# A change to a kernel

A Trainium2 kernel in raw Bass. Each change is traced through the code before it is run; then its result is given, and at the end why.

## The inputs

From the reference program:

~~~python
D_MODEL = 1024
BATCH = 1
SEQ = 512
DEPTH = 1
CHUNK = 64
N_LEFT_CHUNKS = 8
BAND = (N_LEFT_CHUNKS + 1) * CHUNK
A_HEADS = 8
A_HEAD_DIM = 64
A_WIDTH = A_HEADS * A_HEAD_DIM
REL_CLIP = 256
B_HEADS = 8
B_HEAD_DIM = 64
B_WIDTH = B_HEADS * B_HEAD_DIM
IDX_HEADS = 8
IDX_DIM = 32
TOPK_MAX = 256
Q_BLOCK = 128
ROPE_THETA = 500000.0
ROT_DIM_B = B_HEAD_DIM // 4
ROT_DIM_IDX = IDX_DIM // 4
EPS = 1e-6
NEG = -1e30
SPLIT_SIZES = (
    A_WIDTH, A_WIDTH, A_WIDTH, A_WIDTH,
    B_WIDTH, B_HEAD_DIM, B_HEAD_DIM, B_WIDTH,
    IDX_HEADS * IDX_DIM, IDX_DIM, IDX_HEADS,
    D_MODEL, D_MODEL,
)
IN_WIDTH = sum(SPLIT_SIZES)
DEPTH_2 = 2
N_MIXERS = 2
N_A_LAYERS = (DEPTH_2 + 1) // 2
N_B_LAYERS = DEPTH_2 // 2
HG_HEADS = 6
HG_KDIM = 128
HG_VDIM = 128
HG_CHUNK = 64
HG_F = HG_HEADS * HG_KDIM
HG_V = HG_HEADS * HG_VDIM
MLA_HEADS = 6
MLA_Q_LORA = 384
MLA_KV_LORA = 256
MLA_NOPE = 128
MLA_ROPE = 64
MLA_QK = MLA_NOPE + MLA_ROPE
MLA_VDIM = 128
ROPE_THETA_2 = 10000.0
MIX_W = 768
def setup_inputs(seed=0):
    out = dict(first_inputs(seed))
    for name, value in second_inputs(seed + 1).items():
        if name != "x":
            out[name + "_2"] = value
    return out
def setup_inputs(seed=0):
    import zlib
    import numpy as np
    out = dict(_drawn_inputs(seed))
    spreads = {}
    factors = {'norm_gain': 3.452,
     'b_merge': 8.0,
     'rel_bias': 5.569,
     'mix_norm_g_2': 3.402,
     'ffn_norm_g_2': 2.84,
     'mem_norm_g_2': 8.0,
     'mem_q_norm_g_2': 8.0,
     'mem_k_norm_g_2': 8.0,
     'conv_b_2': 2.913,
     'hg_lb_logits_2': 2.902,
     'hg_out_norm_g_2': 4.622,
     'mla_qa_norm_g_2': 8.0,
     'mla_kva_norm_g_2': 8.0,
     'mla_q_norm_g_2': 8.0,
     'mla_k_norm_g_2': 8.0}
    for name, (base, spread) in spreads.items():
        noise = np.random.default_rng([zlib.crc32(name.encode()), seed]).standard_normal(out[name].shape)
        drawn = base * np.exp(spread * noise) if base else spread * noise
        out[name] = __import__('jax').numpy.asarray(drawn.astype(out[name].dtype))
    for name, factor in factors.items():
        out[name] = (out[name] * factor).astype(out[name].dtype)
    return out
~~~

## The kernel

This version passes the check below. Parts that the changes do not touch are left out, as marked.

~~~python
import itertools
from contextlib import ExitStack
import numpy as np
import concourse.bass as bass
from concourse import mybir
F32 = mybir.dt.float32
F32R = mybir.dt.float32r
I32 = mybir.dt.int32
I8 = mybir.dt.int8
ALU = mybir.AluOpType
ACT = mybir.ActivationFunctionType
P = 128
TOK = 512
NT = TOK // P
D = 1024
KD = D // P
# ... lines 17 to 22 left out
DH = 64
NHEAD = 8
# ... lines 25 to 31 left out
RING = 4
SPLIT = 2
# ... lines 34 to 46 left out
        self.slabs, self.banks, self.kts, self.empties = slabs, banks, kts, empties
        self.done = slabs[-1] + 1
# ... lines 49 to 51 left out
    jobs, emptied, place, before, n, u, at_ = {}, [], [], [], 0, 0, 0
# ... lines 53 to 135 left out
JOBS, EMPTIED, PLACE, BEFORE, NSLAB = plan_stream()
NSLAB += SPLIT
HALVED = [1] + list(range(JOBS["mk01"].slabs[0], JOBS["qm00"].slabs[0] + 1)) + [JOBS["wo02"].slabs[0]]
# ... lines 139 to 157 left out
HEADS, GROUPS = plan_heads()
def spread_of(name):
    return HEADS[name][0] - 2 * (name[:2] in ("ho", "kn"))
def rooted(q):
    return q - (q > 5)
SCALED = [f"{g}{k}" for g in ("ga", "gb", "za", "zb") for k in range(KD if g[0] == "z" else 4)]
# ... lines 164 to 169 stand in the diff
WO0 = [6, 7, 0, 1, 2, 3, 4, 5]
_t1 = 6.28125
_t2 = float(np.round((2 * np.pi - _t1) * 2 ** 20) / 2 ** 20)
TURN = (_t1, _t2, float(2 * np.pi - _t1 - _t2))
HALFTURN = 3.1415925
ROUND = 12582912.0
def build(nc, stream, xt_in, memt_in, pars, convp, consts, rope_tabs, toep, masks8, resets, cz_in, pos_in, out):
    with ExitStack() as ctx:
        BASE = 16512
        KB = 1024
        def at(name, shape, kb, dt=F32):
            return nc.alloc_sbuf_tensor_at(name, shape, dt, offset=BASE + int(kb * KB))
        def bank(name):
            return ctx.enter_context(nc.psum_tensor(name, [P, TOK], F32))
        def sem(name):
            return ctx.enter_context(nc.semaphore(name))
# ... lines 186 to 188 left out
        RAW = at("RAW", [P, RING, SLAB], 48)
        WH = at("WH", [P, SPLIT, SLAB], 64, F32R)
        WL = at("WL", [P, SPLIT, SLAB], 72, F32R)
# ... lines 192 to 202 left out
        TMP = at("TMP", [P, 2, TOK], 110)
# ... lines 204 to 208 left out
        A0 = 115
        QA = at("QA", [P, 4, TOK], A0 + 0)
        KA = at("KA", [P, 4, TOK], A0 + 8)
        VA = at("VA", [P, NT, 512], A0 + 16)
        QB = at("QB", [P, 4, TOK], A0 + 24)
# ... lines 214 to 220 left out
        KBT = at("KBT", [P, TOK], A0 + 58)
        COSB = at("COSB", [P, TOK], A0 + 60)
        SINB = at("SINB", [P, TOK], A0 + 62)
        PT2 = at("PT2", [P, 2, TOK], A0 + 60)
        VB = at("VB", [P, NT, DH], A0 + 64)
# ... lines 226 to 233 stand in the diff
        YAL = at("YAL", [P, 4, TOK], A0 + 8, F32R)
        YBL = at("YBL", [P, 4, TOK], A0 + 16, F32R)
        YBH = at("YBH", [P, 4, TOK], A0 + 24, F32R)
        MH = at("MH", [P, KD, TOK], A0 + 32, F32R)
        ML = at("ML", [P, KD, TOK], A0 + 48, F32R)
# ... lines 239 to 246 left out
        YH = at("YH", [P, KD, TOK], A0 + 0, F32R)
        YL = at("YL", [P, KD, TOK], A0 + 16, F32R)
        HB = at("HB", [P, HG, TOK], A0 + 0)
# ... lines 250 to 291 left out
        YLM = at("YLM", [P, 2, TOK], A0 + 68, F32R)
# ... lines 293 to 295 left out
        HALF = [slice(0, DH), slice(DH, P)]
# ... lines 297 to 300 left out
        SC = [bank(f"SC{i}") for i in range(2)]
        TB = bank("TB")
        OB = bank("OB")
        DB = [DBS[:, i, :] for i in range(4)] + [TB[:, :]]
        RB = [TB, OB]
        RH = [RS, SB[:, 1, :]]
# ... lines 307 to 311 left out
        def square_at(idx):
            if idx < KN0:
                return SQ[:, idx % 2, :]
            return (SQ[:, 0, :], SQ[:, 1, :], PB[:, 0, :], PB[:, 1, :])[(idx - KN0) % 4]
        GAIN2 = LBC[:, 8:16]
        GAINQK = LBC[:, 1:2]
# ... lines 318 to 323 stand in the diff
            c = COLS[name][0] + i
            return PAR[:, c:c + 1]
        raw_in = [sem(f"raw_in{i}") for i in range(RING)]
        hi_done = sem("hi_done")
        lo_done = sem("lo_done")
        hi_half = sem("hi_half")
# ... lines 330 to 332 left out
        dve_emptied = sem("dve_emptied")
# ... lines 334 to 365 left out
        qn_sum = sem("qn_sum")
        vb_turned = sem("vb_turned")
        acc_done = sem("acc_done")
        xh_done = sem("xh_done")
        xl_done = sem("xl_done")
        kb_high = sem("kb_high")
# ... lines 372 to 377 stand in the diff
        sum_made = sem("sum_made")
        x_back = sem("x_back")
        squared = sem("squared")
        scaled = sem("scaled")
        rot_done = sem("rot_done")
        turn_clear = sem("turn_clear")
        qb_turned = sem("qb_turned")
        roped = sem("roped")
# ... lines 386 to 456 left out
        def flipped(s):
            if s["kind"] == "m0":
                return TB[:, :].rearrange("p (e w) -> p e w", e=2), PT[:, 0, :].rearrange("p (e w) -> p e w", e=2)
            pt = (PT2 if s["kind"] in "ab" else PT3) if s["g"] // 2 % 2 else PT
            return DBS[:, 0:2, 0:s["w"]], pt[:, :, 0:s["w"]]
        def steps_a():
            for p in range(4):
                for i in range(NT):
                    for e in range(2):
# ... lines 466 to 472 stand in the diff
                                   kind="a", grp=p)
        def steps_b():
            for p in range(4):
                for i in range(NT):
                    for e in range(2):
                        r, h = slice(DH * e, DH * e + DH), 2 * p + e
                        w = P * (i + 1)
                        off = {1: 0, 2: 256, 3: 640}.get(i, 0)
                        q = QS[:, h, P * i:P * i + P]
                        yield dict(qk=[(q, KBH[:, 0:w]), (q, KBL[:, 0:w])], w=w,
                                   bias=CHB if i == 0 else MB[:, off:off + w],
                                   v=[VB[:, s, :] for s in range(i + 1)],
                                   bank=OUT2[p % 2], o=OUT2[p % 2][r, P * i:P * i + P], first=(i == 0 and e == 0), last=(i == NT - 1 and e == 1),
                                   kind="b", grp=p)
        def steps_m(l):
            for p in range(2):
                for i in range(NT):
                    for e in range(2):
                        r = slice(DH * e, DH * e + DH)
# ... lines 492 to 494 left out
                        qk = [(stack[:, P * i:P * i + P], k[:, h, :]) for k in k_parts]
                        yield dict(rq=RQM[:, c:c + 1], both=RQM[:, c - e:c - e + 2], qk=qk, w=MEM,
                                   bias=CZ[:, 0:MEM],
                                   v=[MVT[l][:, s, DH * h:DH * h + DH] for s in range(2)],
                                   bank=MOUT[l][p], o=MOUT[l][p][r, P * i:P * i + P], first=(i == 0 and e == 0), last=(i == NT - 1 and e == 1),
                                   kind=f"m{l}", grp=p)
        def steps_l():
            for j in range(0, MLH, 2):
                for i in range(NT):
                    for e in range(2):
# ... lines 505 to 507 left out
                        yield dict(rq=HR[:, GROUPS["qn"][0] % 2, c, :],
# ... lines 509 to 514 left out
                                   kind="l", grp=h)
# ... lines 516 to 524 left out
        for name, it in (("ab", list(steps_a()) + list(steps_b())), ("m0", list(steps_m(0))),
                         ("lm", list(steps_lm()))):
# ... lines 527 to 544 left out
        def _(sp):
# ... lines 546 to 551 left out
            for j in range(2, RING):
                sp.dma_start(RAW[:, j, :], stream[j]).then_inc(raw_in[j], 16)
            for i, t in enumerate((COSI, SINI, COSB, SINB)):
# ... lines 555 to 557 left out
            with sp.Fori(1, NSLAB // RING) as it:
                for j in range(RING):
                    sp.wait_ge(lo_done, it * RING + (j - RING + 1))
                    sp.dma_start(RAW[:, j, :], stream[bass.ds(it * RING + j, 1)].rearrange("o p n -> (o p) n")
                                 ).then_inc(raw_in[j], 16)
            for n in range(NSLAB // RING * RING, NSLAB):
                sp.wait_ge(lo_done, n - RING + 1)
                sp.dma_start(RAW[:, n % RING, :], stream[n]).then_inc(raw_in[n % RING], 16)
            for m in range(KD):
                sp.wait_ge(dve_emptied, EMPTIED[JOBS[f"dn1{m}"].banks[0]][1])
                sp.dma_start(out[m], X[:, m, :]).then_inc(out_done, 16)
            sp.wait_ge(out_done, 16 * KD)
        @block.gpsimd
        def _(pool):
            def low(j, n):
                s = j % SPLIT
                pool.wait_ge(hi_done, n + 1)
                nc.gpsimd.tensor_tensor(WL[:, s, :], RAW[:, j, :], WH[:, s, :].bitcast(F32),
# ... lines 576 to 581 stand in the diff
                    for j in range(RING):
                        low(j, it * RING + j)
                for n in range(b * RING, end):
                    low(n % RING, n)
            def low_in_halves(n):
                a, b = slice(0, SLAB // 2), slice(SLAB // 2, SLAB)
                pool.wait_ge(hi_half, HALVED.index(n) + 1)
                nc.gpsimd.tensor_tensor(WL[:, n % SPLIT, a], RAW[:, n % RING, a], WH[:, n % SPLIT, a].bitcast(F32),
                                        ALU.subtract).then_inc(lo_half, 1)
                pool.wait_ge(hi_done, n + 1)
# ... lines 592 to 601 stand in the diff
            lows(HALVED[-2] + 1, s0 + 1)
            pool.wait_ge(decays_ready, 1)
            pool.wait_ge(exp_done, segments["m0"][-1][1]["g"] + 1)
            for h in range(HG):
                b = HB[:, h, :]
                for l in range(8):
# ... lines 608 to 610 left out
                    elif h:
                        pool.wait_ge(lv_x, 9 * h - 2 * (l == 0))
                    if l < 7:
# ... lines 614 to 617 left out
                        nc.gpsimd.tensor_tensor(ev[:, :, 1, :], bv[:, :, 1, :], ref, ALU.subtract)
                        nc.gpsimd.tensor_tensor(ev[:, :, 0, :], ref, bv[:, :, 0, :], ALU.subtract).then_inc(lv_e, 1)
                    else:
                        bv = b.rearrange("p (n m) -> p n m", m=P)
                        nc.gpsimd.tensor_tensor(e.rearrange("p (n m) -> p n m", m=P),
                                                bv[:, :, P - 1:P].broadcast_to([P, NT, P]), bv, ALU.subtract).then_inc(lv_e, 1)
                    if h and l == 7:
                        low((s0 + h + 1) % RING, s0 + h + 1)
                    if h == 1 and l == 1:
                        pool.wait_ge(lv_w, 10)
                        low((s0 + 1) % RING, s0 + 1)
            n = JOBS["wo02"].slabs[0]
            low((n - 1) % RING, n - 1)
            low_in_halves(n)
            def rope_key_low(h):
                pool.wait_ge(kr_high, h + 1)
                nc.gpsimd.tensor_tensor(KRL[:, h, :], KRD[:, h, :], KRH[:, h, :].bitcast(F32), ALU.subtract).then_inc(kr_low, 1)
            lows(n + 1, JOBS["uqn0"].slabs[0])
# ... lines 636 to 644 left out
        def _(pe):
            mm = nc.tensor.matmul
            def wait_empty(u):
                if BEFORE[u] is not None:
                    who, c = EMPTIED[BEFORE[u]]
                    pe.wait_ge(act_emptied if who == "act" else dve_emptied, c)
# ... lines 651 to 653 left out
            def feature_tiles(name, hi, lo, n=TOK, xready=None, inputs=None):
# ... lines 655 to 658 left out
                for k in range(job.kts):
                    sl = job.slabs[k // 8]
                    s, c = sl % SPLIT, slice(P * (k % 8), P * (k % 8) + P)
                    if sl in HALVED and k % 8 == 0:
                        pe.wait_ge(lo_half, HALVED.index(sl) + 1)
                    elif k % 8 == 0 or sl in HALVED and k % 8 == 4:
                        pe.wait_ge(lo_done, sl + 1)
                    if xready is not None:
                        pe.wait_ge(xl_done, xready + k + 1)
# ... lines 668 to 678 left out
            def packed_tiles(name, operands, part=None):
# ... lines 680 to 683 left out
                for a, (hi, lo) in enumerate(operands):
                    wait_empty(job.banks[a])
# ... lines 686 to 700 left out
            def token_tiles(name, hi, lo, n, tiles=NT, xready=None, part=None):
                job = JOBS[name]
                per = job.kts // len(job.slabs)
                for j, sl in enumerate(job.slabs):
                    s = sl % SPLIT
                    for kk in range(per):
                        k = j * per + kk
                        if sl in HALVED and kk == 0:
                            pe.wait_ge(lo_half, HALVED.index(sl) + 1)
                        elif kk == (per // 2 if sl in HALVED else 0):
                            pe.wait_ge(lo_done, sl + 1)
                        if xready is not None:
                            pe.wait_ge(xl_done, xready + k + 1)
                        for t in range(tiles):
                            if k == 0:
                                wait_empty(job.banks[t])
# ... lines 717 to 737 left out
            def spread(o, src):
                for t in range(src.shape[-1] // P):
                    last = nc.tensor.transpose(o[:, P * t:P * t + P], src[:, P * t:P * t + P], IDENT)
# ... lines 741 to 753 left out
            def attention(seg, banks_read, beside=None, pieces=lambda k: 2 * (k >= 2), third=(), turned=()):
                n, twos, late = len(seg), seg[0][0]["kind"] == "a", seg[0][0]["kind"] == "m1"
                def values_of(pair):
                    pe.wait_ge(pt_done, pair[0]["g"] // 2 + 1)
                    if pair[0]["first"] and pair[1]["left"]:
                        pe.wait_ge(o_out, pair[1]["left"])
                    nv = len(pair[0]["v"])
                    _, pt = flipped(pair[0])
                    for t in range(nv):
                        for e, s in enumerate(pair):
# ... lines 764 to 767 left out
                for k in range(n + 3 + late):
                    if k < n:
                        pair = seg[k]
                        if pair[0]["scored"] and "rq" in pair[0]:
                            pe.wait_ge(score_read, pair[0]["scored"] - SCALED0)
                        elif pair[0]["scored"]:
# ... lines 774 to 779 stand in the diff
                        if pair[0]["kind"] == "m1":
                            pe.wait_ge(mk_low, 4)
                            pe.wait_ge(qm_low, 4)
                        if pair[0]["kind"] == "l" and pair[0]["first"]:
                            pe.wait_ge(kr_low, pair[1]["grp"] + 1)
                            pe.wait_ge(qr_low, pair[1]["grp"] + 1)
                        parts = range(len(pair[0]["qk"]))
                        for a, s in ([(a, s) for s in pair for a in parts] if pair[0]["kind"] == "m1" else itertools.product(parts, pair)):
                            last = mm(s["score"][:, 0:s["w"]], *s["qk"][a], start=(a == 0), stop=(a == len(s["qk"]) - 1))
                            if a == len(s["qk"]) - 1:
# ... lines 790 to 798 left out
                    if 2 <= k < n + 2:
                        pair = seg[k - 2]
                        if pair[0]["g"]:
                            pe.wait_ge(pt_done, pair[0]["g"] // 2)
                        tb, _ = flipped(pair[0])
                        for wait in turned if k == 2 else ():
                            pe.wait_ge(*wait)
                        for e, s in enumerate(pair):
# ... lines 807 to 810 left out
            def rotate(r, mat, src, ready):
                pe.wait_ge(*ready)
                if r >= 2:
                    pe.wait_ge(roped, r - 1 if r < 8 else r)
                mm(RB[r % 2 if r < 8 else 0][:, :], mat, src, start=True, stop=True).then_inc(rot_done, 1)
# ... lines 816 to 832 left out
            def head_spread(name, bank_=None):
# ... lines 834 to 839 left out
                src = HB[:, int(name[2]), :] if group[:2] == "ho" else RH[q % 2]
                if group == "mk":
                    c = slice(MEM * (q % 2), MEM * (q % 2) + MEM)
                    bank_, src = (SC[1], OB)[q // 2][:, c], RH[q // 2][:, c]
                spread(bank_ if bank_ is not None else (SC[1], OB)[q % 2], src[:, 0:n]).then_inc(hs_rb, 1)
# ... lines 845 to 850 left out
            for k, _ in enumerate(feature_tiles("iq1", xh, xl)):
                if k == 6:
# ... lines 853 to 857 left out
                    last.then_inc(vb_turned, 1)
            norm_spread(0)
            feature_job("ikb", xh, xl)
            pe.wait_ge(vb_turned, 2)
# ... lines 862 to 869 left out
            pe.wait_ge(roped, 4)
# ... lines 871 to 885 left out
            pe.wait_ge(*emptied("ka3", dve_emptied))
            pe.wait_ge(*emptied("va"))
# ... lines 888 to 985 left out
            first, second = (feature_tiles(f"wo0{k}", lambda j: YH[:, WO0[j], :],
# ... lines 987 to 1145 left out
            pe.wait_ge(roped, 12)
# ... lines 1147 to 1160 left out
        def _(act):
            A = nc.scalar.activation
            split_next = [0]
            def high(n, turn=0, turns=0):
                if n >= SPLIT:
                    act.wait_ge(slab_used, turn * turns + (n - SPLIT + 1))
                act.wait_ge(raw_in[n % RING], turn * (16 * turns // RING) + 16 * (n // RING + 1))
                if n in HALVED:
                    A(WH[:, n % SPLIT, 0:SLAB // 2], RAW[:, n % RING, 0:SLAB // 2], ACT.Copy).then_inc(hi_half, 1)
                    A(WH[:, n % SPLIT, SLAB // 2:], RAW[:, n % RING, SLAB // 2:], ACT.Copy).then_inc(hi_done, 1)
                else:
                    A(WH[:, n % SPLIT, :], RAW[:, n % RING, :], ACT.Copy).then_inc(hi_done, 1)
# ... lines 1173 to 1180 left out
            def job_ready(name):
                split_past(name)
                act.wait_ge(slab_used, JOBS[name].done)
# ... lines 1184 to 1186 left out
            def norm_squares(ni, src, ready, n=TOK, tiles=range(KD)):
                for k in tiles:
# ... lines 1189 to 1191 left out
                    A(SQ[:, k % 2, 0:n] if k else PB[:, 0, 0:n], src(k), ACT.Square).then_inc(sq_done, 1)
# ... lines 1193 to 1201 left out
            def late_tile(k, dk, b, gain, final=None):
# ... lines 1203 to 1209 left out
                A(flat(X[:, dk, :]), DB[b][:, :], ACT.Copy).then_inc(x_back, 1)
            def head_square(idx, src, n=TOK):
# ... lines 1212 to 1217 left out
                A(square_at(idx)[:, 0:n], src, ACT.Square).then_inc(hs_sq, 1)
# ... lines 1219 to 1227 left out
            def attention(seg, after=None, ending=None, outputs=False):
                n = len(seg)
                def high_out(pair):
                    for s in pair:
                        if s["last"]:
                            act.wait_ge(pv_done, s["g"] // 2 + 1)
                            A(YH1[:, s["grp"] + 6 * (s["kind"] == "m1"), :], s["bank"][:, :], ACT.Copy).then_inc(o_high, 1)
                for k in range(n + 1):
# ... lines 1236 to 1247 left out
                    if k >= 1:
# ... lines 1249 to 1254 left out
                        A(pt, tb, ACT.Copy).then_inc(pt_done, 1)
# ... lines 1256 to 1279 left out
            A(SQ[0:72, 1, :], DB[JOBS["vbiw"].bank()][0:72, :], ACT.Copy).then_inc(act_emptied, 1)
# ... lines 1281 to 1284 left out
            act.wait_ge(vb_turned, 1)
# ... lines 1286 to 1290 left out
            last.then_inc(vb_turned, 1)
# ... lines 1292 to 1294 left out
            for a in range(P // IDXD):
                A(IK[IDXD * a:IDXD * a + IDXD, :], both[DH:DH + IDXD, :], ACT.Copy)
            for half in HALF:
                last = A(KBT[half, :], both[0:DH, :], ACT.Copy)
# ... lines 1299 to 1302 left out
            for i in range(1, NT):
                w = P * (i + 1)
                for h in range(IDXH):
# ... lines 1306 to 1309 left out
                    n += 1
                    if n in (4, 8):
                        split_past(f"qa{n // 4 + 1}")
                    elif n % 4 == 0:
                        split_past(f"ka{n // 4 - 3}")
            act.wait_ge(roped, 4)
# ... lines 1316 to 1324 stand in the diff
                else:
                    split_past("va")
# ... lines 1327 to 1332 stand in the diff
                for to, at_ in ((DH * h, DH * h + 8), (DH * h + 8, DH * h)):
                    act.dma_start(QBT[to:to + 8, :, :], QB[at_:at_ + 8, :, :]).then_inc(qb_turned, 16)
            def scaled_evac(name, *args, **kw):
                split_past(name)
                act.wait_ge(xscaled, SCALED.index(name) + 1)
                evac(name, *args, **kw)
            def query_high(p):
                act.wait_ge(roped, 5 + p)
                for e, r in enumerate(HALF):
# ... lines 1342 to 1357 stand in the diff
            scaled_evac("za7", ZA[:, 7, :], ACT.Identity, bias=col("bm0", 7))
            act.wait_ge(act_emptied, EMPTIED[JOBS["za7"].banks[0]][1])
            act.wait_ge(pv_done, segments["ab"][-1][0]["g"] // 2 + 1)
            for a in range(2):
                act.dma_start(MRAW[a][:, :, :], memt_in[:, 4 * a:4 * a + 4, :]).then_inc(mem_in, 16)
# ... lines 1363 to 1392 left out
            def memory_squares(l):
                for k in range(2):
                    act.wait_ge(dve_emptied, EMPTIED[JOBS[f"mk{l}{k}"].banks[0]][1])
# ... lines 1396 to 1410 left out
            act.wait_ge(act_emptied, EMPTIED[JOBS["qm01"].banks[0]][1])
            for k in range(2):
                head_square(HEADS[f"qm0{k}"][1][0], QM[:, k, :])
            for k in range(HG):
# ... lines 1415 to 1422 left out
                if k in (1, 2):
                    A(QMS0[HALF[k - 1], k - 1:4:2, :], QM[HALF[k - 1], :, :], ACT.Copy).then_inc(qm0_high, 1)
                if k in (3, 4):
                    act.wait_ge(hs_done, HEADS["mk01"][0] + 1)
                    for half in (HALF[k - 3], HALF[4 - k]):
                        A(MKH0[half, k - 3:4:2, :], MKT[0][HALF[k - 3], :, :], ACT.Copy).then_inc(mk0_high, 1)
            for k in range(HG):
                if k == 4:
                    split_past("hq0")
                act.wait_ge(act_emptied, EMPTIED[JOBS[f"hf{k}"].banks[0]][1])
# ... lines 1433 to 1441 left out
            def next_slab(s):
# ... lines 1443 to 1447 left out
                if s["g"] % 2 and k == 3:
                    act.wait_ge(slab_used, JOBS["hv0"].done)
# ... lines 1450 to 1458 left out
            act.wait_ge(slab_used, JOBS["hv1"].done)
            values(1, (0, 1))
            act.wait_ge(act_emptied, EMPTIED[JOBS["hv1"].banks[1]][1])
# ... lines 1462 to 1464 left out
            def head_out(h):
                act.wait_ge(ho_mm, h + 1)
                A(HQ[:, h, :], OB[:, :], ACT.Copy).then_inc(ho_out, 1)
# ... lines 1468 to 1470 left out
            def square(use, src):
                if use >= 2:
                    act.wait_ge(hs_ss, HEADS[f"ho{use - 2}"][1][0] + 1)
                A(TMP[:, use % 2, :], src, ACT.Square).then_inc(hs_sq, 1)
            def output_high(h, bank_):
                act.wait_ge(out_made, h + 1)
                A(YH[:, h, :], bank_, ACT.Copy).then_inc(yh_made, 1)
# ... lines 1478 to 1515 left out
            def tail(l, ni):
# ... lines 1517 to 1522 left out
                with act.Fori(0, FF // 2) as it:
                    for jj in range(2):
# ... lines 1525 to 1533 left out
                        act.wait_ge(dve_emptied, it * 4 + (EMPTIED[u0 + 2 * jj][1]))
# ... lines 1535 to 1550 left out
            def evacuated(name, t=0):
                act.wait_ge(act_emptied, EMPTIED[JOBS[name].banks[t]][1])
# ... lines 1553 to 1646 left out
        def _(dve):
# ... lines 1648 to 1665 left out
            def first_scaled(name):
                dve.wait_ge(slab_used, JOBS[name].done)
                b = DB[JOBS[name].bank()]
                V.tensor_tensor(b, b, ROOT0[:, :], ALU.mult).then_inc(xscaled, 1)
            def first_out(name, dst, scale=1.0):
                dve.wait_ge(slab_used, JOBS[name].done)
                V.scalar_tensor_tensor(dst, DB[JOBS[name].bank()], scale, ROOT0[:, :], ALU.mult, ALU.mult).then_inc(dve_emptied, 1)
# ... lines 1673 to 1679 left out
            def rope(r, x, cos, sin, turned, ready):
                dve.wait_ge(*ready)
                if r:
                    dve.wait_ge(roped, r)
                link(V.tensor_tensor(TMP[:, 0, :], turned, sin, ALU.mult))
                link(V.tensor_tensor(x, x, cos, ALU.mult))
                V.tensor_tensor(x, x, TMP[:, 0, :], ALU.add).then_inc(roped, 1)
            def late_low(k, dk, b, gain, sums=((SC[1], SQ),)):
                dve.wait_ge(x_back, k + 1)
                V.scalar_tensor_tensor(flat(XL[:, dk, :]), DB[b], gain, flat(XH[:, dk, :]).bitcast(F32), ALU.mult, ALU.subtract
                                       ).then_inc(dve_emptied, 1)
# ... lines 1691 to 1712 left out
            def group_out(s):
                dve.wait_ge(pv_done, s["g"] // 2 + 1)
                p, src = s["grp"], s["bank"][:, :]
                if s["kind"] in "ab":
# ... lines 1717 to 1719 left out
                    src = TMP[:, 0, :]
# ... lines 1721 to 1723 left out
                else:
                    t = p + 6 * (s["kind"] == "m1")
                    dve.wait_ge(o_high, LATENT_OUT[t] - 10)
                    V.tensor_tensor(YL1[:, t, :], src, YH1[:, t, :].bitcast(F32), ALU.subtract).then_inc(o_out, 1)
# ... lines 1728 to 1730 left out
                low = YLM[:, p, :] if s["kind"] == "m0" else lo[:, t, :]
                V.tensor_tensor(low, src, hi[:, t, :].bitcast(F32), ALU.subtract).then_inc(o_out, 1)
                if src is not s["bank"]:
                    dve.wait_ge(o_out, s["group"] + 1)
            def attention(seg, beside=None, keep=False, between=None):
# ... lines 1736 to 1746 left out
                for k in range(n + 4 + late):
# ... lines 1748 to 1751 left out
                    if k < n:
                        for s in seg[k]:
                            g = s["g"]
                            if s["kind"] == "a" and s["first"]:
                                dve.wait_ge(toep_in[s["grp"] % 2], 16 * (1 + s["grp"] // 2))
                            dve.wait_ge(qk_done, seg[k][1]["g"] + 1 if s["kind"] == "m1" else g + 1)
# ... lines 1758 to 1786 left out
            for k in range(KD):
                dve.wait_ge(x_in[k], 16)
                dve.wait_ge(xh_done, k + 1)
                V.scalar_tensor_tensor(XL[:, k, :], X[:, k, :], col("norm_gain", k), XH[:, k, :].bitcast(F32), ALU.mult,
                                       ALU.subtract).then_inc(xl_done, 1)
# ... lines 1792 to 1802 left out
            V.tensor_tensor(LBC[:, 12:18], lg[2], mx, ALU.subtract).then_inc(lb_e, 1)
# ... lines 1804 to 1827 left out
            first_out("qa1", QA[:, 1, :], DH ** -0.5)
            n, off = 0, 0
            for i in range(1, NT):
                w = P * (i + 1)
                sc = MB[:, off:off + w]
                for h in range(IDXH):
# ... lines 1834 to 1841 left out
                    if n in (4, 8):
                        first_out(f"qa{n // 4 + 1}", QA[:, n // 4 + 1, :], DH ** -0.5)
                    elif n % 4 == 0:
                        first_out(f"ka{n // 4 - 3}", KA[:, n // 4 - 3, :])
                off += w
            dve.wait_ge(iacc_done, n)
            def selection():
                off = 0
                for i in range(1, NT):
# ... lines 1851 to 1853 left out
                    for _ in range(TOPK // 8):
                        link(V.max(MX8[:, :], sc))
                        link(V.match_replace(sc, MX8[:, :], sc, TAKEN))
                        yield
                    link(V.tensor_scalar(sc, sc, 0.5 * (TAKEN + BARRED), NEG, ALU.is_gt, ALU.mult))
                    off += w
            chosen = selection()
            for _ in range(40):
# ... lines 1862 to 1869 stand in the diff
                if k and k % 4 == 0:
                    first_scaled(f"za{k // 4 - 1}")
# ... lines 1872 to 1881 stand in the diff
            for k in range(KD):
                first_scaled(f"zb{k}")
                j = JOBS[f"pab{k}"]
                dve.wait_ge(slab_used, j.done)
                dve.wait_ge(za_gate, k + 1)
                V.tensor_tensor(TMP[:, 0, :], DB[j.bank()][:, :], ZA[:, k, :], ALU.mult).then_inc(dve_emptied, 1)
                dve.wait_ge(act_emptied, EMPTIED[JOBS[f"zb{k}"].banks[0]][1])
                V.tensor_tensor(TMP[:, 1, :], DB[j.bank(1)][:, :], SQ[:, k % 2, :], ALU.mult).then_inc(dve_emptied, 1)
                dve.wait_ge(dve_emptied, EMPTIED[j.banks[1]][1])
# ... lines 1891 to 1898 left out
            for k in range(KD):
                j = JOBS[f"o1_{k}"]
                dve.wait_ge(slab_used, j.done)
                V.tensor_tensor(DB[j.bank()], DB[j.bank()], X[:, k, :], ALU.add).then_inc(sum_made, 1)
                for a in range(3 * k, min(3 * k + 3, 2 * KD)):
                    l, t = a // KD, a % KD
                    c = slice(MEM * l, MEM * l + MEM)
                    dve.wait_ge(xh_done, XLB[1] + a + 1)
                    V.scalar_tensor_tensor(MXL[:, t, c], memory(t), col(f"mem{l}", t), MXH[:, t, c].bitcast(F32), ALU.mult,
                                           ALU.subtract).then_inc(xl_done, 1)
# ... lines 1909 to 1921 left out
            def memory_keys(l):
                for k in range(2):
                    j = JOBS[f"mk{l}{k}"]
                    dve.wait_ge(slab_used, j.done)
                    V.tensor_tensor(MKT[l][:, k, :], DB[j.bank()][:, 0:MEM], ROOTM[:, :], ALU.mult).then_inc(dve_emptied, 1)
# ... lines 1927 to 1935 left out
            for src, dst in ((24, RS), (20, TMP[:, 0, :])):
                V.tensor_copy(dst[:, 0:TOK].rearrange("p (t n) -> p t n", n=P),
                              ST[:, src:src + 4].rearrange("p (t o) -> p t o", o=1).broadcast_to([P, NT, P])).then_inc(rs_ready, 1)
# ... lines 1939 to 1948 left out
            def root_scaled(name):
                dve.wait_ge(slab_used, JOBS[name].done)
# ... lines 1951 to 1977 left out
            for e, r in enumerate(HALF):
                dve.wait_ge(qm0_high, e + 1)
                for p in range(2):
                    V.tensor_tensor(QMS0[HALF[1 - e], 2 * p + e, :], QM[r, p, :], QMS0[r, 2 * p + e, :].bitcast(F32),
                                    ALU.subtract).then_inc(qm0_low, 1)
            root_scaled("hf5")
            for e, r in enumerate(HALF):
                dve.wait_ge(mk0_high, 2 * e + 2)
                for half in HALF:
                    V.tensor_tensor(MKL0[half, e:4:2, :], MKT[0][r, :, :], MKH0[r, e:4:2, :].bitcast(F32),
                                    ALU.subtract).then_inc(mk0_low, 1)
# ... lines 1989 to 2003 left out
            def gate(h):
                dve.wait_ge(hg_tanh, h + 1)
                V.scalar_tensor_tensor(HGT[:, h, :], HGT[:, h, :], 1.0, DB[JOBS[f"hg{h}"].bank()], ALU.add, ALU.mult
                                       ).then_inc(dve_emptied, 1)
            def output_made(h, bank_):
                dve.wait_ge(hs_rb, spread_of(f"ho{h}") + 1)
                link(V.scalar_tensor_tensor(bank_, HQ[:, h, :], LBC[:, 0:1], bank_, ALU.mult, ALU.mult))
                dve.wait_ge(dve_emptied, EMPTIED[JOBS[f"hg{h}"].banks[0]][1])
                V.tensor_tensor(bank_, bank_, HGT[:, h, :], ALU.mult).then_inc(out_made, 1)
            def output_gated(h):
                dve.wait_ge(hs_sq, HEADS[f"ho{h}"][1][0] + 1)
                dve.wait_ge(dve_emptied, EMPTIED[JOBS[f"hg{h}"].banks[0]][1])
                link(V.scalar_tensor_tensor(HQ[:, h, :], HQ[:, h, :], LBC[:, 0:1], HGT[:, h, :], ALU.mult, ALU.mult))
            def output_low(h, bank_):
                dve.wait_ge(yh_made, h + 1)
                V.tensor_tensor(YL[:, YLSLOT[h], :], bank_, YH[:, h, :].bitcast(F32), ALU.subtract).then_inc(hs_done, 1)
# ... lines 2020 to 2119 left out
            def tail(l, ni, gain):
# ... lines 2121 to 2135 left out
                with dve.Fori(0, FF // 2) as it:
                    for jj in range(2):
                        pair = it * 2 + (base + jj)
# ... lines 2139 to 2249 left out
            def keys(*heads):
# ... lines 2251 to 2279 left out
def host_layout(inputs):
# ... lines 2281 to 2284 left out
    qa, ka, va, ga, qb, kb, vb, gb, iq, ik, iw, za, zb = (w_in[:, o[i]:o[i + 1]] for i in range(13))
# ... lines 2286 to 2296 left out
    def token(name, w):
        t, slabs = tiles(w), JOBS[name].slabs
# ... lines 2299 to 2411 left out
    return dict(stream=stream, xt=xt, memt=memt, pars=pars, convp=convp, consts=consts, rope=rope_tabs,
                toep=toep, masks8=masks8, resets=resets, cz=cz, pos=f["positions_2"][0].astype(np.int32))
# ... lines 2414 to 2427 left out
~~~

## The check

Each version is built for the chip and then run in the instruction-level simulator with its race detector on. The run must end, and the outputs must be finite and agree with the reference within bounds. A version can fail by a data race, a semaphore race, a deadlock, NaN or inf, wrong values, a read of memory that it has not written, or a refusal by the build. The simulator fills memory that was never written with NaN and refuses most reads of bytes that still belong to an earlier tile.

## Change 1, to the kernel above

~~~diff
--- before.py
+++ after.py
@@ -164,6 +164,7 @@
 SPREAD_AT = [(4, 4), (5, 4), (5, 6)]
 GATE_AT = {0: [1, 2, 4, 5, 7, 7], 5: [0, 1, 1, 2, 2, 3, 4, 5]}
 CROSSED = {(0, 1): 0, (1, 2): 1, (2, 3): 2, (0, 2): 3, (1, 3): 4, (0, 3): 5}
+KEY_ORDER = [0, 2, 1, 3]
 YLSLOT = [0, 6, 2, 3, 4, 5]
 LATENT_OUT = [11, 12, 14, 15, 16, 17, 13, 18]
 WO1 = [0, 1, 6, 2, 3, 4, 5, 7]
@@ -226,8 +227,11 @@
         IW = at("IW", [P, NT, IDXH], A0 + 65)
         MB = at("MB", [P, 1152], A0 + 66)
         ZA = at("ZA", [P, KD, TOK], A0 + 71)
-        QBT = at("QBT", [P, 4, TOK], A0 + 71)
+        QBT = at("QBT", [P, 4, TOK], 100)
         QS = at("QS", [P, NHEAD, TOK], 0, F32R)
+        QAL = at("QAL", [P, 4, TOK], A0 + 0, F32R)
+        KAS = at("KAS", [P, NHEAD, TOK], A0 + 0, F32R)
+        KAL = at("KAL", [P, NHEAD, TOK], A0 + 71, F32R)
         KBH = at("KBH", [P, TOK], A0 + 56, F32R)
         KBL = at("KBL", [P, TOK], A0 + 90, F32R)
         YAH = at("YAH", [P, 4, TOK], A0 + 0, F32R)
@@ -318,6 +322,10 @@
         GAINM = [LBC[:, 2 + l:3 + l] for l in range(2)]
         def memory(k):
             return MRAW[k // 4][:, k % 4, :]
+        def key_high(p, e):
+            return KAS[:, 2 * KEY_ORDER.index(p) + e, :]
+        def key_low(p, e):
+            return KAL[:, 2 * p + e, :]
         def flat(t):
             return t if len(t.shape) == 2 else t.rearrange("p o n -> p (o n)")
         def col(name, i=0):
@@ -372,6 +380,13 @@
         kb_low = sem("kb_low")
         qs_high = sem("qs_high")
         qs_low = sem("qs_low")
+        qa_high = sem("qa_high")
+        qa_low = sem("qa_low")
+        qa_in = sem("qa_in")
+        ka_high = sem("ka_high")
+        ka_in = sem("ka_in")
+        ka_low = sem("ka_low")
+        ka_moved = sem("ka_moved")
         x_again = sem("x_again")
         rscaled = sem("rscaled")
         root_sq = sem("root_sq")
@@ -466,7 +481,8 @@
                         r = slice(DH * e, DH * e + DH)
                         w = P * (i + 1)
                         h = 2 * p + e
-                        yield dict(qk=[(QA[r, p, P * i:P * i + P], KA[r, p, 0:w])], w=w,
+                        q = QS[:, h, P * i:P * i + P]
+                        yield dict(qk=[(q, key_high(p, e)[:, 0:w]), (q, key_low(p, e)[:, 0:w])], w=w,
                                    bias=TP[:, p % 2, e, TOK - w:TOK],
                                    v=[VA[:, s, DH * h:DH * h + DH] for s in range(i + 1)],
                                    bank=OUT2[p % 2], o=OUT2[p % 2][r, P * i:P * i + P], first=(i == 0 and e == 0), last=(i == NT - 1 and e == 1),
@@ -576,6 +592,10 @@
                                         ALU.subtract).then_inc(lo_done, 1)
             def lows(first, end):
                 a, b = -(-first // RING), end // RING
+                if b <= a:
+                    for n in range(first, end):
+                        low(n % RING, n)
+                    return
                 for n in range(first, a * RING):
                     low(n % RING, n)
                 with pool.Fori(a, b) as it:
@@ -592,10 +612,33 @@
                 nc.gpsimd.tensor_tensor(WL[:, n % SPLIT, b], RAW[:, n % RING, b], WH[:, n % SPLIT, b].bitcast(F32),
                                         ALU.subtract).then_inc(lo_done, 1)
             s0 = JOBS["hg0"].slabs[0]
-            nc.gpsimd.memset(QBT[:, :, :], 0.0).then_inc(turn_clear, 1)
             low(0, 0)
             low_in_halves(1)
-            lows(2, JOBS["za7"].done + SPLIT)
+            def query_rest(p):
+                pool.wait_ge(qa_high, p + 1)
+                nc.gpsimd.tensor_tensor(QAL[:, p, :], QA[:, p, :], QS[:, 2 * p, :].bitcast(F32),
+                                        ALU.subtract).then_inc(qa_low, 1)
+            def key_rest(p):
+                pool.wait_ge(ka_high, KEY_ORDER.index(p) + 1)
+                nc.gpsimd.tensor_tensor(key_low(p, 0), KA[:, p, :], key_high(p, 0).bitcast(F32),
+                                        ALU.subtract).then_inc(ka_low, 1)
+            n = JOBS["va"].slabs[0] + 1
+            lows(2, n)
+            for p in range(4):
+                low((n + p) % RING, n + p)
+                query_rest(p)
+            pool.wait_ge(vb_turned, 1)
+            pool.wait_ge(roped, 4)
+            nc.gpsimd.memset(QBT[:, :, :], 0.0).then_inc(turn_clear, 1)
+            m = JOBS["ga0"].slabs[0] + 1
+            lows(n + 4, m)
+            for p in KEY_ORDER[:2]:
+                key_rest(p)
+            for p in KEY_ORDER[2:]:
+                low(m % RING, m)
+                m += 1
+                key_rest(p)
+            lows(m, JOBS["za7"].done + SPLIT)
             lows(JOBS["za7"].done + SPLIT, HALVED[1])
             for n in HALVED[1:-1]:
                 low_in_halves(n)
@@ -774,6 +817,9 @@
                             pe.wait_ge(bm_done, pair[0]["scored"])
                         for wait in third if k == 2 else ():
                             pe.wait_ge(*wait)
+                        if pair[0]["kind"] == "a" and k == 0:
+                            pe.wait_ge(qa_in, 48)
+                            pe.wait_ge(ka_in, 32)
                         if pair[0]["kind"] == "b" and pair[0]["first"]:
                             pe.wait_ge(kb_low, 1)
                             pe.wait_ge(qs_low, 2 * pair[0]["grp"] + 2)
@@ -1316,9 +1362,28 @@
             for p in range(2):
                 act.dma_start(TP[:, p, :, :], toep[p]).then_inc(toep_in[p], 16)
             A(KBH[:, :], KBT[:, :], ACT.Copy).then_inc(kb_high, 1)
+            def first_query_high(p):
+                act.wait_ge(dve_emptied, EMPTIED[JOBS[f"qa{p}"].banks[0]][1])
+                A(QS[:, 2 * p, :], QA[:, p, :], ACT.Copy).then_inc(qa_high, 1)
+            def first_key_high(p):
+                act.wait_ge(dve_emptied, EMPTIED[JOBS[f"ka{p}"].banks[0]][1])
+                A(key_high(p, 0), KA[:, p, :], ACT.Copy).then_inc(ka_high, 1)
+            def rows_to(out, src, done):
+                act.dma_start(out.bitcast(F32), src.bitcast(F32)).then_inc(done, 16)
+            low_half, high_half = HALF
+            even, odd = slice(0, NHEAD, 2), slice(1, NHEAD, 2)
+            act.wait_ge(xl_done, KD)
+            first_query_high(0)
+            first_query_high(1)
             while split_next[0] < JOBS["va"].done + SPLIT - 1:
                 high(split_next[0])
                 split_next[0] += 1
+                if split_next[0] == JOBS["va"].done - 1:
+                    first_query_high(2)
+                    first_query_high(3)
+                elif split_next[0] == JOBS["va"].done:
+                    act.wait_ge(qa_high, 4)
+                    rows_to(QS[high_half, odd, :], QS[high_half, even, :], qa_in)
             for t in range(NT):
                 if t < NT - 1:
                     act.wait_ge(va_part, t + 1)
@@ -1327,6 +1392,15 @@
                 A(VA[:, t, :], DB[JOBS["va"].bank(t)][:, :], ACT.Identity, scale=NR[:, t, :]).then_inc(act_emptied, 1)
             for k in range(4):
                 evac(f"qb{k}", QB[:, k, :], scale=DH ** -0.5)
+                if k == 0:
+                    act.wait_ge(qa_low, 4)
+                    act.wait_ge(qa_in, 16)
+                    rows_to(QS[low_half, odd, :], QAL[high_half, :, :], qa_in)
+                    rows_to(QS[high_half, even, :], QAL[low_half, :, :], qa_in)
+                if k == 2:
+                    act.wait_ge(qa_in, 48)
+                    for p in KEY_ORDER[:2]:
+                        first_key_high(p)
             act.wait_ge(turn_clear, 1)
             act.wait_ge(act_emptied, EMPTIED[JOBS["qb3"].banks[0]][1])
             for h in range(P // DH):
@@ -1342,16 +1416,27 @@
                     A(QS[r, 2 * p + e, :], QB[r, p, :], ACT.Copy).then_inc(qs_high, 1)
             for k in range(4):
                 scaled_evac(f"ga{k}", GA[:, k, :], ACT.Silu)
-                if k == 3:
-                    query_high(0)
+                if k == 0:
+                    act.wait_ge(ka_low, 2)
+                    for p in KEY_ORDER[2:]:
+                        first_key_high(p)
+                if k >= 2:
+                    keys = (KAS, KAL)[k - 2]
+                    act.wait_ge(ka_low, 4)
+                    rows_to(keys[high_half, odd, :], keys[high_half, even, :], ka_moved)
+                    rows_to(keys[low_half, odd, :], keys[high_half, even, :], ka_moved)
             for k in range(4):
                 scaled_evac(f"gb{k}", GB[:, k, :], ACT.Silu)
-                if k < 3:
-                    query_high(k + 1)
+                if k == 0:
+                    act.wait_ge(ka_moved, 64)
+                    for keys in (KAS, KAL):
+                        rows_to(keys[high_half, even, :], keys[low_half, even, :], ka_in)
             def next_bias(s):
                 done, at_ = divmod(s["g"] // 2 - 5, 4)
                 if s is segments["ab"][s["g"] // 2][0] and at_ == 0 and done >= 0:
                     scaled_evac(f"za{done}", ZA[:, done, :], ACT.Identity, bias=col("bm0", done))
+                if s["kind"] == "a" and s["last"]:
+                    query_high(s["grp"])
                 if s["kind"] == "a" and s["last"] and s["grp"] < 2:
                     act.dma_start(TP[:, s["grp"], :, :], toep[s["grp"] + 2]).then_inc(toep_in[s["grp"]], 16)
             attention(segments["ab"], next_bias)
@@ -1862,8 +1947,8 @@
                 next(chosen)
             for k in range(8):
                 first_scaled(SCALED[k])
-                if 2 <= k < 6:
-                    rope(2 + k, QB[:, k - 2, :], COSB[:, :], SINB[:, :], QBT[:, k - 2, :], (qb_turned, 16 * 4))
+                if 1 <= k < 5:
+                    rope(3 + k, QB[:, k - 1, :], COSB[:, :], SINB[:, :], QBT[:, k - 1, :], (qb_turned, 16 * 4))
                 for _ in range(3 if k < 2 else KD if k == 6 else 0):
                     next(chosen, None)
             def gates_scaled(k):
@@ -1872,10 +1957,11 @@
                 if k == 0:
                     dve.wait_ge(kb_high, 1)
                     V.tensor_tensor(KBL[:, :], KBT[:, :], KBH[:, :].bitcast(F32), ALU.subtract).then_inc(kb_low, 1)
-                if 1 <= k <= NHEAD:
-                    p, e = divmod(k - 1, 2)
-                    dve.wait_ge(qs_high, k)
-                    V.tensor_tensor(QS[HALF[1 - e], k - 1, :], QB[HALF[e], p, :], QS[HALF[e], k - 1, :].bitcast(F32),
+                p, e = k // 4 - 1, k % 4 - 1
+                if 0 <= p < 4 and 0 <= e < 2:
+                    h = 2 * p + e
+                    dve.wait_ge(qs_high, h + 1)
+                    V.tensor_tensor(QS[HALF[1 - e], h, :], QB[HALF[e], p, :], QS[HALF[e], h, :].bitcast(F32),
                                     ALU.subtract).then_inc(qs_low, 1)
             attention(segments["ab"], between=gates_scaled)
             dve.wait_ge(o_out, 8)
~~~

### Trace

**Step 1. Hunks in order.**
- `KEY_ORDER = [0, 2, 1, 3]` is added.
- QBT moves from A0+71 to 100 KB. QAL and KAS are placed at A0+0, KAL at A0+71.
- `key_high` and `key_low` map (p, e) to slots. Seven semaphores are added.
- `steps_a` becomes two stacked matmuls on QS, KAS and KAL.
- `lows` gets a short-range branch. Pool gains `query_rest`, `key_rest` and a later memset.
- PE waits `qa_in` 48 and `ka_in` 32 before the first "a" pair.
- ScalarE gains high copies and eight row DMAs. `query_high` moves into attention.
- VectorE ropes one trip earlier, and its QS low writes move to other k.

**Step 2. Algebra.** For even h, QS low rows come from ScalarE's high copy of head 2p, and the high rows from `QAL[low_half]`. For odd h, the high rows come from `QS[high_half, even]` and the low rows from `QAL[high_half]`. Each column therefore holds one head's high and low parts over 128 partitions. Keys need the same head in both halves. The odd slot takes the even slot's high rows twice, and afterwards the even slot's high rows take its low rows. Query (high+low) times key high, plus the same times key low, is the full product. Heads match: QS uses 2p+e, KAS uses 2·index(p)+e, KAL uses 2p+e.

**Step 3. Bytes of KAS.** A slot is 2 KiB. Slots 0–3 are QA/QAL and slots 4–7 are KA[0..3]. By `KEY_ORDER`, p=0 has slots 0,1; p=2 has 2,3; p=1 has 4,5; p=3 has 6,7. Does a high copy destroy something unread? Copies for p=0 and 2 hit QAL[0] and QAL[2], and come after `act.wait_ge(qa_in, 48)`, when all QAL reads have landed. Copy p=1 hits KA[0] and p=3 hits KA[2]; both follow `ka_low, 2`, which is `key_rest(0)` and `key_rest(2)`. Odd slots 5 and 7 are KA[1] and KA[3], written after `ka_low, 4`. All are ordered.

**Step 4. QAL over QA.** The subtraction is in place at equal addresses on Pool, element by element. The next users of those bytes wait on `qa_low` 4. QS at 0 KB may lie over X, whose place is left out; `xl_done, KD` covers VectorE's printed reads of X.

**Step 5. DMA counts.** `qa_in` 16 is waited while only one DMA has been issued. 48 is the full sum of three. `ka_moved` 64 is all four and `ka_in` 32 both. No partial count is used, as the Trainium skill's DMA page requires. The second QS move overwrites `QS[high_half, even]`, a source of the first, and comes after `qa_in` 16; Pool's read of it is covered by `qa_low` 4. Both sides of `rows_to` are bitcast to F32, so the float32r-destination cast that the page limits to GpSimd does not arise. Whether the builder objects to a DMA as producer of a float32r operand is not printed.

**Step 6. Slab handshake, queries.** RAW spans 16 KiB over four slots, so SLAB is 1024 and va takes four slabs v..v+3; `done` is v+4. Pool does lows through v, then low(v+1), rest 0, low(v+2), rest 1, low(v+3), rest 2, low(v+4), rest 3. ScalarE makes highs 0 and 1 first. It makes highs 2 and 3 when `split_next` reaches v+3, before high(v+3), and high(v+4) last. high(v+3) needs `slab_used` v+2, so low(v+1), which Pool has passed because rest 0 needs only `qa_high` 1. low(v+3) needs high(v+3), reached without Pool's rest 2. No cycle appears. The checkpoints are hit if `split_next` enters at v+2 or less; the body of `split_past` is left out, but its visible use gives v+2 after ka3.

**Step 7. Slab handshake, keys.** Assuming qb0..3 are v+4..v+7 and ga0 is v+8, m is v+9. Pool does v+5..v+8, then rest 0 and rest 2, needing `ka_high` 2 after qb2's evacuation. That evacuation needs slab v+6 only. ScalarE then waits `ka_low` 2 after ga0, which uses slab v+8, already lowered. Pool's low(v+9) needs high(v+9), issued for qb3. Rest 1 needs `ka_high` 3. low(v+10) needs high(v+10), issued for ga0. `ka_low` 4 is waited after ga2, which uses slab v+10, lowered before rest 3. This closes too. `turn_clear` comes before lows(v+5), gated only by `vb_turned` and `roped`, both earlier events.

**Step 8. The new `lows` branch.** With b equal to a or below, the old code could repeat or overrun slabs. The branch visits first..end-1 once. For b above a the older path remains.

**Step 9. Outputs over keys.** YAH[t] is slot t and YAL[t] is slot 4+t. Group 0's output would overwrite slot 4, which is p=1's high key. Can group 1 still be reading it? VectorE's loop runs to `n + 4`, pointing to output of pair 3 at k=7. There `if k < n` waits `qk_done` for pair 7, group 1's last. Group 2's YAL[2] is slot 6 (p=3); its output begins at k=15, after pair 15's scores. Groups 1 and 3 hit finished keys. The group output's place in the trip is left out; the offset fits and explains `KEY_ORDER`.

**Step 10. ZA over KAL.** za0 is written at pair 5 into KAL slot 0 (group 0, finished at 3). za1 comes at 9 into slot 1; za2 at 13 and za3 at 17 hit group 1, finished at 7. za4 at 21 follows all "a" pairs. Safe.

**Step 11. QS reuse for "b".** `query_high(p)` runs at the last "a" step of group p, i=3 and e=1, whose scores followed all QS reads of that group. VectorE's low writes fall at k=5,6, 9,10, 13,14 and 17,18, after `qs_high` h+1. PE's pair 16 needs `qs_low` 2 and pair 28 needs 8. QB is overwritten by YBH only from about k=23. No wait points backwards.

**Step 12. QBT at 100 KB.** It spans 100–108 KB, below TMP at 110. Its neighbours are in left-out lines. The waits on `vb_turned` and `roped` 4 suggest SQ lived there; Pool also follows slab v+4, after va's use and ka3's emptying. Ropes precede VectorE's attention, so ScalarE's attention buffers follow them.

**Step 13. Weighing.** No fault follows from the printed lines. The riskiest access is the group output over slots 4 and 6, closed by the `qk_done` wait for pair k. Remaining doubt sits with QBT's neighbours and the DMA-produced float32r operands. The forecast is a pass.

Verdict before the run: it passes the check (chance of passing: 77 in 100).

### Result

The version passed the check. It also gave the right result on a Trainium2 chip.

## Why change 1 passed

A near version failed with a semaphore race:

~~~text
SemaphoreRace: Activation (I-7582) waits for semaphore $166 ka_moved >= 32, which can be met by Activation (I-7564) (incremented it to 16), Activation (I-7565) (incremented it to 32) and also by Activation (I-7573) (incremented it to 48), Activation (I-7574) (incremented it to 64): on hardware the wait may pass after either.
~~~

From that version to this one:

~~~diff
--- before.py
+++ after.py
@@ -1428,8 +1428,8 @@
             for k in range(4):
                 scaled_evac(f"gb{k}", GB[:, k, :], ACT.Silu)
-                if k < 2:
-                    keys = (KAS, KAL)[k]
-                    act.wait_ge(ka_moved, 32 * (k + 1))
-                    rows_to(keys[high_half, even, :], keys[low_half, even, :], ka_in)
+                if k == 0:
+                    act.wait_ge(ka_moved, 64)
+                    for keys in (KAS, KAL):
+                        rows_to(keys[high_half, even, :], keys[low_half, even, :], ka_in)
             def next_bias(s):
                 done, at_ = divmod(s["g"] // 2 - 5, 4)
~~~

The easiest place to break is the key spreading. ScalarE issues four DMAs that all increment `ka_moved` (two on KAS after ga2, two on KAL after ga3). It then overwrites `keys[high_half, even, :]`, which was their source.

`act.wait_ge(ka_moved, 64)` keeps this right. 64 is 4 × 16, the full sum, so it can pass only when all four have landed.

The near version waited for 32 before moving KAS, with all four DMAs already issued. The message says this wait could be met by I-7564 and I-7565, and also by I-7573 and I-7574. The latter are likely the KAL pair. Where the packets concerned run on different DMA engines, KAS rows could then be overwritten while a copy still read them.

The rule is in the message and in the Trainium skill's DMA page: completion is not FIFO per issuing engine, and DMAs in flight that share a semaphore can fill each other's count.

`qa_in` escapes this because its wait for 16 comes when only one DMA has been issued, and 48 is the sum of all three. `ka_in` 32 is both of its DMAs.

The overlays hold as well. By `KEY_ORDER`, `first_key_high` for p=1 and p=3 lands on KA[0] and KA[2] only after `act.wait_ge(ka_low, 2)`.

The trace in hindsight. The forecast was right. Step 5 decided it: "`ka_moved` 64 is all four".

False steps:
- Step 1: "eight row DMAs". There are 3 on `qa_in`, 4 on `ka_moved` and 2 on `ka_in`, nine in all.
- Step 8: "With b equal to a or below, the old code could repeat or overrun slabs". With b equal to a, the two plain loops alone give each slab once (what `Fori` does with its empty range is not printed); only with b below a do the plain loops repeat or overrun.
- Step 5: "The second QS move overwrites `QS[high_half, even]`". It is the third of the three DMAs on `qa_in`; the second writes `QS[low_half, odd]`. Both are issued after `qa_in` 16, so the ordering stands.
- Step 6: "which Pool has passed because rest 0 needs only `qa_high` 1". low(v+1) stands before rest 0 in Pool's order and does not depend on it; rest 0 matters only for low(v+2) and later.
- Step 12: "after va's use". high(v+4) waits for `slab_used` v+3, which covers three of va's four slabs.

Steps 4, 6, 7, 9 and 12 leaned on left-out lines or assumed positions. The pass settles, for this check, QBT's neighbours and float32r operands moved by DMA; the separate chip run gave the right result.

To carry over. When DMA batches on one semaphore feed a later overwrite, list every DMA already issued at each wait. Require the threshold to be their full sum, unless each DMA it leaves out is ordered after the completion of those it counts, or give each batch its own semaphore.
